# A change to a kernel

A Trainium2 kernel in raw Bass. Each change is traced through the code before it is run; then its result is given, and at the end why.

## The inputs

From the reference program:

~~~python
D_MODEL = 1024
BATCH = 1
SEQ = 256
DEPTH = 2
CHUNK = 64
Q_BLOCK = 128
N_MIXERS = 3
N_HEADS = 16
HEAD_DIM = D_MODEL // N_HEADS
INNER = N_HEADS * HEAD_DIM
IDX_HEADS = 8
IDX_DIM = 64
TOPK_MAX = 256
DIFF_HEADS = N_HEADS // 2
DIFF_DIM = HEAD_DIM
ROPE_THETA = 10000.0
LN_EPS = 1e-5
RMS_EPS = 1e-5
ALPHA = (2.0 * DEPTH) ** 0.25
BETA = (8.0 * DEPTH) ** -0.25
A_IN = 4 * INNER + IDX_HEADS * IDX_DIM + IDX_HEADS + IDX_DIM
B_IN = 4 * INNER
C_IN = 4 * INNER
N_MEM = 256
GRID_W = 64
EPS = 1e-6
FOURIER_GROUPS = 4
FOURIER_GROUP_DIM = D_MODEL // 8
FOURIER_WIDTH = FOURIER_GROUPS * FOURIER_GROUP_DIM
NA_HEADS = 4
NA_HEAD_DIM = D_MODEL // 8
NA_WIDTH = NA_HEADS * NA_HEAD_DIM
NA_KH = 8
NA_KW = 16
AB_IN_WIDTH = FOURIER_WIDTH + 3 * NA_WIDTH
AB_OUT_WIDTH = FOURIER_WIDTH + NA_WIDTH
CONV_WIDTH = 3
XA_HEADS = 4
XA_HEAD_DIM = D_MODEL // XA_HEADS
D_FF = 2 * D_MODEL
N_EVEN = (DEPTH + 1) // 2
N_ODD = DEPTH // 2
_drawn_inputs = setup_inputs
def setup_inputs(seed=0):
    out = dict(first_inputs(seed))
    for name, value in second_inputs(seed + 1).items():
        if name != "x":
            out[name + "_2"] = value
    return out
def setup_inputs(seed=0):
    import zlib
    import numpy as np
    out = dict(_drawn_inputs(seed))
    spreads = {}
    factors = {'rpb_2': 8.0, 'xa_norm_g_2': 3.354, 'ffn_conv_b_2': 3.534}
    for name, (base, spread) in spreads.items():
        noise = np.random.default_rng([zlib.crc32(name.encode()), seed]).standard_normal(out[name].shape)
        drawn = base * np.exp(spread * noise) if base else spread * noise
        out[name] = __import__('jax').numpy.asarray(drawn.astype(out[name].dtype))
    for name, factor in factors.items():
        out[name] = (out[name] * factor).astype(out[name].dtype)
    return out
~~~

## The kernel

This version passes the check below. Parts that the changes do not touch are left out, as marked.

~~~python
import math
from contextlib import ExitStack
import numpy as np
import concourse.bass as bass
from concourse import mybir
F32 = mybir.dt.float32
F32R = mybir.dt.float32r
ALU = mybir.AluOpType
ACT = mybir.ActivationFunctionType
P = 128
D = 1024
S = 256
# ... lines 13 to 18 left out
NH = D // HD
# ... lines 20 to 31 left out
                  ("fconv0", 48), ("fconv1", 48), ("fbias0", 16), ("fbias1", 16)):
    VEC[_name] = _at
    _at += _n
NVEC = _at
CST = {}
_at = 0
for _name, _n in (("ident", 128), ("cos", 128), ("sin", 128), ("adm", 512), ("beforeneg", 384),
                  ("tri", 128), ("colneg", 256)):
    CST[_name] = (_at, _at + _n)
    _at += _n
NCST = _at
WARM_UP = 16
class Phase:
    pass
def schedule():
    phases, at, count = {}, 0, {"act": 0, "dve": 0}
    order = []
    def add(name, chunks, reader, outs=None, deep=1, wide=False, apart=False):
        nonlocal at
        p = Phase()
        p.name, p.n0, p.n, p.deep, p.reader = name, at, chunks, deep, reader
        p.outs = outs if outs is not None else chunks // deep
        p.base = count[reader]
        p.end = p.base + p.outs
        count[reader] += p.outs
        p.wide, p.apart = wide, apart
        p.prev = order[-1] if order else None
        p.before = order[-2] if len(order) >= 2 else None
        p.pair = 0 if p.prev is None else p.prev.pair if p.prev.apart else 2 - p.prev.pair
        at += chunks
        phases[name] = p
        order.append(p)
    add("qi", 2, "act", wide=True)
    add("qa", 4, "act", wide=True)
    add("ka", 4, "act", wide=True)
    add("ga", 4, "act")
    add("va", 4, "act", wide=True)
    add("attA", 0, "dve", 8)
    add("oa", 4, "dve")
    add("kx0", 4, "dve")
    add("gb", 4, "act")
    add("vb", 4, "act", wide=True)
    add("qkb", 8, "act")
    add("attB", 0, "dve", 8)
    add("ob", 4, "dve")
    add("kx1", 4, "dve")
    add("zf", 2, "act", wide=True)
    add("qn", 2, "dve", apart=True)
    add("kn", 2, "dve", apart=True)
    add("vn", 2, "act", wide=True)
    add("fourier", 0, "dve", 4)
    add("attN", 0, "dve", 4)
    add("oab", 4, "dve")
    for l in "01":
        if l == "1":
            add("cb", 4, "dve", apart=True)
            add("cc", 4, "dve", apart=True)
            add("cu", 4, "dve")
# ... lines 90 to 96 stand in the diff
        add("fg" + l, 8, "dve")
        if l == "0":
            add("fd0", 8, "dve", apart=True, deep=2)
        else:
            add("fd1", 8, "dve", 4, wide=True)
    return phases, at
PH, NCHUNK = schedule()
HALF = KT * P
def place(p, c):
    if p.deep == 2 and c < 4:
        return c % 2, c // 2
    return c // p.deep, c % p.deep
def complete(p, c):
    return place(p, c)[1] == p.deep - 1
def bases(*uses):
    table, n = {}, 0
    for name, times in uses:
        table[name] = n
        n += times
    return table
TOKBASE = bases(("qi", 1), ("qa", 2), ("ka", 2), ("va", 2), ("vb", 2), ("zf", 1), ("vn", 1), ("vx0", 2), ("vx1", 2), ("fd1", 2))
XBASE = bases(*[(u, 4) for u in ("first", "B", "mix0", "xa0", "ffn0", "mix1", "xa1", "ffn1")])
GBASE = bases(("A", 8), ("B", 8), ("ffn0", 8), ("conv", 4), ("ffn1", 8))
YBASE = bases(("A", 8), ("B", 8), ("F", 4), ("N", 4), ("X0", 4), ("ffn0", 8), ("conv", 4), ("X1", 4), ("ffn1", 8))
UBASE = bases(("A", 16), ("N", 4), ("X0", 4), ("X1", 4))
# ... lines 122 to 128 stand in the diff
SQ = bases(*[(u, 4) for u in POW])
def build(nc, w, xt, memt, vecs, cst, wkw, dft, rpb, gain, out):
    ctx = ExitStack()
    with ctx:
        def sb(name, shape, dt=F32):
            return ctx.enter_context(nc.sbuf_tensor(name, shape, dt))
        def sem(name):
            return ctx.enter_context(nc.semaphore(name))
        raw = sb("raw", [P, RAW_SLOTS, 2, HALF])
        wh = sb("wh", [P, 2, 2, HALF], F32R)
        wl = sb("wl", [P, 2, 2, HALF], F32R)
        h = sb("h", [P, KT, S])
        xx = sb("xx", [P, 2, KT, S], F32R)
        yy = sb("yy", [P, 2, 2 * KT, S], F32R)
        xh, xl = [xx[:, q, :, :] for q in range(2)]
        yh, yl = [yy[:, q, :, :] for q in range(2)]
        qz = sb("qz", [P, NH, S])
        kt = sb("kt", [P, KT, S])
        v = sb("v", [P, 2, D])
        gt = sb("gt", [P, KT, S])
        work = sb("work", [P, 12 * 512])
        cs = sb("cs", [P, NCST])
        vec = sb("vec", [P, NVEC])
        ones = sb("ones", [P, P])
        half = sb("half", [P, 2])
        acc = sb("acc", [P, S])
        rb = sb("rb", [P, S])
        rb_m = sb("rb_m", [P, S])
        rt_m = sb("rt_m", [P, 2])
        diag = sb("diag", [P, 2, P])
        stat = sb("stat", [P, 2])
        rt = sb("rt", [P, 2])
        ssq = sb("ssq", [P, 2, 2])
        wi = sb("wi", [P, 2, IH])
        top8 = sb("top8", [P, 2, 8])
        nmax = sb("nmax", [P, 28, 2])
        esum = sb("esum", [P, 28, 2])
        erec = sb("erec", [P, 28, 2])
        banks = ctx.enter_context(nc.psum_tensor("banks", [P, 8, 512], F32))
        bank = [banks[:, i, :] for i in range(8)]
        k_scratch = nc.dram_tensor("k_scratch", [2, P, KT * S], F32, kind="Internal").ap()
        m_scratch = nc.dram_tensor("m_scratch", [2, P, KT * S], F32, kind="Internal").ap()
        def wk(i):
            return work[:, 512 * i:512 * i + 512]
        def wk3(i):
            return wk(i).rearrange("p (a b) -> p a b", a=2)
        def c_(name):
            a, b = CST[name]
            return cs[:, a:b]
        def vc(name, j):
            return vec[:, VEC[name] + j:VEC[name] + j + 1]
        def b3(i):
            return bank[i][:, :].rearrange("p (a b) -> p a b", a=2)
        ident = c_("ident")
        cosT, sinT = [c_(name).rearrange("p (t i) -> p t i", t=2) for name in ("cos", "sin")]
        adm = c_("adm").rearrange("p (a b) -> p a b", a=2)
        qi = gt
        ki = work[:, 11 * 512:11 * 512 + 256]
# ... lines 187 to 189 left out
        nabias = qz[:, 4:12, :].rearrange("p (h t) s -> p h t s", t=2)
        def nabias_of(a):
            return nabias[:, a, :, :].rearrange("p t s -> p (t s)")
        u_tok = qz[:, 12:16, :].rearrange("p a b -> p (a b)").rearrange("p (t n) -> p t n", t=2)
# ... lines 194 to 215 left out
        FIRST_HALF, B_EARLY = 5, 11
        third = [qz[:, 12 + 2 * i:14 + 2 * i, :].rearrange("p a b -> p (a b)") for i in range(2)]
# ... lines 218 to 228 left out
        def apart(p, o):
# ... lines 230 to 314 left out
        def _(pe):
            def enter(p):
                if p.prev is not None and p.prev.apart:
# ... lines 318 to 320 left out
            def project(name, operand, ready=None, hooks={}, tile0=0):
# ... lines 322 to 325 left out
                def round_(i, first, hooks=hooks, ready=ready, last=False):
                    for c in range(per):
                        apart = p.apart and not (last and p.deep > 1 and c >= p.deep)
# ... lines 329 to 332 left out
                        if p.apart:
                            b = banks[:, p.pair ^ 2 * o:, :]
                            if first and o and eighths == 0:
                                pe.wait_ge(evac[p.prev.reader], p.prev.end)
                        k0 = eighths * KT
                        early = ready if o == 0 else None
                        if eighths == 0 and not first:
                            pe.wait_ge(evac[p.reader], 2 * i + (p.base + o - 1))
                        def product(k, q, j):
                            kk, part = tile0 + k0 + k, slice(j * P, j * P + P)
                            o_, w_ = (oh, oh, ol)[q], (wh, wl, wh)[q]
                            weights = w_[:, slot, j, k * P:k * P + P]
                            both_open = p.deep > 1 or ready is not None and c == 0
                            if p.apart:
                                at = slice(S, 2 * S) if q == 2 and apart else slice(0, S)
                                return pe.matmul(b[:, j, at], weights, o_[:, kk, :], start=k0 + k == 0 and q == 0,
                                                 stop=k0 + k == KT * p.deep - 1 and q == 2, skip_group_check=True)
                            return pe.matmul(b[:, j, :], weights, o_[:, kk, :],
                                             start=k0 + k == 0 and q == 0 and (j == 0 or not both_open),
                                             stop=k0 + k == KT * p.deep - 1 and q == 2, skip_group_check=both_open)
                        def apart_product(k, j):
                            pe.matmul(b[:, j, :], wh[:, slot, j, k * P:k * P + P], operand[:, :, tile0 + k0 + k, :],
                                      start=k0 + k == 0, stop=False, skip_group_check=True)
                            return pe.matmul(b[:, j, 0:S], wl[:, slot, j, k * P:k * P + P], oh[:, tile0 + k0 + k, :],
                                             start=False, stop=k0 + k == KT * p.deep - 1, skip_group_check=True)
                        def split_wait(j):
                            pe.wait_ge(lo_ready, 2 * n + (j + 1))
                        def steps(j, tiles):
                            if early:
                                for k in tiles:
                                    if j == 0:
                                        pe.wait_ge(*early(k0 + k)[0])
                                    for q in range(2):
                                        product(k, q, j)
                            for k in tiles:
                                if early and j == 0:
                                    pe.wait_ge(*early(k0 + k)[1])
                                if apart and not early:
                                    mm = apart_product(k, j)
                                else:
                                    for q in range(2 if early else 0, 3):
                                        mm = product(k, q, j)
                                if k == KT - 1:
                                    mm.then_inc(w_used, 1)
                                if hooks and (per * i + c, j, k) in hooks:
                                    hooks[per * i + c, j, k]()
                        if early:
                            for tiles in (range(KT - 2), range(KT - 2, KT)):
                                for j in range(2):
                                    if tiles[0] == 0:
                                        split_wait(j)
                                    steps(j, tiles)
                        else:
                            for j in range(2):
                                split_wait(j)
                                steps(j, range(KT))
                rounds = p.n // per
                if p.apart:
                    round_(0, True)
                    if rounds > 2:
                        with pe.Fori(1, rounds - 1) as i:
                            round_(i, False, {}, None)
                    if rounds > 1:
                        round_(rounds - 1, False, {}, None, last=True)
                elif hooks or p.base < 2:
                    once = rounds if rounds < 3 else 1 + max(c for c, _, _ in hooks) // per
                    for i in range(once):
                        round_(i, i == 0)
                    if once < rounds:
                        with pe.Fori(once, rounds) as i:
                            round_(i, False, {})
                elif rounds == 1:
                    round_(0, True)
                else:
                    with pe.Fori(0, rounds) as i:
                        round_(i, False)
            def project_tokens(name, oh, ol, ready=None, hooks={}, tile0=0, order=(0, 1, 2)):
                p = PH[name]
                enter(p)
                for c in range(p.n):
                    n = p.n0 + c
                    slot = n % 2
                    for half in range(2):
                        early = ready is not None and c < 2
                        if early:
                            hi_, lo_ = ready(4 * c + 2 * half)
                            pe.wait_ge(*hi_)
                            pe.wait_ge(hi_ready, 2 * n + half + 1)
                        else:
                            pe.wait_ge(lo_ready, 2 * n + half + 1)
                        def product(t, e, q, last):
                            k = 4 * (c % 2) + 2 * half + e
                            mm = pe.matmul(bank[p.pair + t][:, :], (oh, oh, ol)[q][:, tile0 + k, t * P:t * P + P],
                                           (wh, wl, wh)[q][:, slot, half, e * 2 * CW:(e + 1) * 2 * CW],
                                           start=k == 0 and q == 0, stop=k == KT - 1 and last, skip_group_check=True)
                            if last and e == 1:
                                if t == 1:
                                    mm.then_inc(w_used, 1)
                                elif half == 1 and c % 2 == 1:
                                    mm.then_inc(tok_full, 1)
                        def free(t):
                            if c >= 2 and c % 2 == 0 and half == 0:
                                pe.wait_ge(evac[p.reader], p.base + c - 1 + t)
                        if early:
                            for q in order:
                                if q == 1:
                                    pe.wait_ge(lo_ready, 2 * n + half + 1)
                                if q == 2:
                                    pe.wait_ge(*lo_)
                                for t in range(2):
                                    for e in range(2):
                                        product(t, e, q, q == order[-1])
                        for t in range(2):
                            if not early:
                                free(t)
                                for e in range(2):
                                    for q in range(3):
                                        product(t, e, q, q == 2)
                            if (c, half, t) in hooks:
                                hooks[c, half, t]()
            def turn_stream(t):
                if t:
                    pe.wait_ge(h_kept, t)
                else:
                    pe.wait_ge(t_evac, UBASE["X1"] + 4)
                    pe.wait_ge(dve_evac, PH["ox1"].end)
# ... lines 459 to 502 left out
            def y_ready(key, low, base, tiles):
                return lambda k: ((y_hi, YBASE[key] + k // tiles + 1), (low, base + k // tiles + 1))
# ... lines 505 to 507 left out
            def scores(name, a):
# ... lines 509 to 511 left out
                if name[0] == "X":
                    pe.wait_ge(dve_evac, PH["qx" + name[1]].base + a + 1)
                for t in range(2):
                    part = slice(t * P, t * P + P)
                    if name == "N":
                        ops = [(qz[:, a, part], kt[:, a, :])]
                    else:
                        ops = [(qz[:, 2 * a + j, part], kt[:, 2 * a + j, :]) for j in range(2)]
# ... lines 520 to 522 left out
            def score_pair(*heads):
# ... lines 524 to 526 left out
                for t in range(2):
                    for a in heads:
                        r = slice(HD * (a % 2), HD * (a % 2) + HD)
                        mm = pe.matmul(logit_bank("A", a)[:, NEAR[t]], qz[r, a // 2, t * P:t * P + P],
# ... lines 531 to 630 left out
            project_tokens("qi", xh, xl, x_ready("first"), order=(0, 2, 1),
                           hooks={(1, i // 2, i % 2): then((indexer_keys, i // 2, half_k[i % 2])) for i in range(4)})
            project_tokens("qa", xh, xl, hooks={
# ... lines 634 to 637 left out
            project_tokens("ka", xh, xl, hooks={
# ... lines 639 to 642 left out
            project("ga", xx, hooks={(1, 0, 2): then((turn_unit, 8)), (1, 1, 3): then((turn_unit, 9)),
# ... lines 644 to 651 left out
            project_tokens("va", xh, xl, hooks={
# ... lines 653 to 659 left out
            project("kx0", yy, tile0=KT, hooks=layer_norm_hooks("0"))
# ... lines 661 to 663 left out
            def z_scores(*heads):
# ... lines 665 to 670 left out
                for late in range(2):
                    for a in heads:
                        b, r = logit_bank("B", a), slice(HD * (a % 2), HD * (a % 2) + HD)
                        if late:
                            pe.matmul(b[:, S:S + P], kt[r, a // 2, LATE], qz[r, a // 2, LATE],
                                      start=True, stop=True).then_inc(z_full, 1)
                        else:
                            pe.matmul(b[:, 0:S], kt[r, a // 2, 0:P], qz[r, a // 2, :], start=True, stop=True)
# ... lines 679 to 700 left out
            hooks = {(2, 0, 7): lambda: z_scores(0, 1)}
            for t in range(B_EARLY):
                c, j = divmod(FIRST_HALF + t, 2)
                if t % 2:
                    late = divmod(FIRST_HALF + t + 1, 2)
                    hooks[late + (0,)] = lambda t=t: z_scores(t + 1, t + 2)
                if t >= 2:
                    hooks[c, j, 1] = lambda t=t: z_sums(t - 2)
                if t >= 5:
                    hooks[c, j, 3] = lambda t=t: z_values(t - 5)
            assert B_EARLY % 2 and FIRST_HALF + B_EARLY == 2 * PH["qkb"].n
            project("qkb", xx, hooks=hooks)
# ... lines 713 to 719 left out
            project("kx1", yy, tile0=KT, hooks=layer_norm_hooks("1"))
            project_tokens("zf", xh, xl, x_ready("mix0"), {(0, 1, 1): lambda: stats("mix0"), (1, 1, 0): lambda: bcast("mix0")})
            project("qn", xx)
            project("kn", xx)
            project_tokens("vn", xh, xl)
            pe.wait_ge(dve_evac, PH["kn"].end)
# ... lines 726 to 754 left out
            for l in "01":
                if l == "1":
                    project("cb", xx, x_ready("mix1"), hooks=norm_hooks("mix1"))
                    project("cc", xx)
# ... lines 759 to 763 left out
                def first_scores(a, l=l):
                    if a == 0:
                        pe.wait_ge(k_back, 16 * int(l) + 16)
                        pe.wait_ge(rb_ready, RBS["xa" + l] + 1)
                    scores("X" + l, a)
                project("qx" + l, xx, x_ready("xa" + l),
                        hooks={**norm_hooks("xa" + l), (2, 1, 3): lambda: first_scores(0),
                               (3, 1, 3): lambda: first_scores(1)})
                pa = PH["attX" + l]
                soft_attention("X" + l, 4,
                               lambda a, b: [(b3(b)[:, j, :], slice(CW * a + P * j, CW * a + P * j + P)) for j in range(2)],
                               1, pa, "vx" + l)
                project("ox" + l, yy, y_ready("X" + l, dve_evac, pa.base, 2))
                project("fu" + l, xx, x_ready("ffn" + l), hooks=norm_hooks("ffn" + l))
# ... lines 778 to 780 left out
                else:
                    project("fg1", xx, hooks={(0, 1, 2): lambda: turn_stream(0), (1, 1, 2): lambda: turn_stream(1)})
                    project_last(y_ready("ffn1", g_lo, GBASE["ffn1"], 2))
        @block.scalar
        def _(act):
# ... lines 786 to 797 left out
            def chunks(name, evacuate=None, split=0, last=None, hold=False, skip=0, between={}, low=None):
                p = PH[name]
                for c in range(p.n):
                    n = p.n0 + c
                    for j in range(2):
                        if c == p.n - 1 and j == 1 and last is not None:
                            last()
                        if 2 * c + j >= split and not (hold and 2 * c + j == 2 * p.n - 1):
                            hi(2 * n + 3 + j)
                        if (c, j) in between:
                            between[c, j]()
                    if low is not None:
                        act.wait_ge(w_used, 2 * n + 2)
                        act.activation(low[:, 2 * c:2 * c + 2, :], apart(p, c)[1], ACT.Copy).then_inc(low_out, 1)
                    if p.wide and evacuate is not None:
                        if c % 2 and c // 2 >= skip:
                            for t in range(2):
                                if t == 0:
                                    act.wait_ge(tok_full, TOKBASE[name] + c // 2 + 1)
                                else:
                                    act.wait_ge(w_used, 2 * n + 2)
                                evacuate(c // 2, t, bank[p.pair + t][:, :])
                    elif c % p.deep == p.deep - 1 and evacuate is not None:
                        if p.reader == "act":
                            act.wait_ge(w_used, 2 * n + 2)
                        evacuate(c // p.deep, b3(p.pair + c // p.deep % 2))
# ... lines 824 to 860 left out
            def spreading(name):
                def f(c, b):
                    if c == 0:
                        spread(name)
                return f
# ... lines 866 to 868 left out
            def exponentials(name, t):
                u = UBASE[name] + t
                held = 5 if name == "A" else 3
                if t >= held:
                    act.wait_ge(t_full, u - held + 1)
                for q in range(2):
                    act.wait_ge(s_read, 2 * u + q + 1)
                    act.activation(probs(name, t)[:, rows(name)[q]], wk(t % 2)[:, rows(name)[q]], ACT.Exp,
                                   bias=nmax[:, u, q:q + 1], scale=-1.0,
                                   accum_out=esum[:, u, q:q + 1]).then_inc(e_done, 1)
# ... lines 879 to 884 left out
            def soft_attention(name, heads, high, lag, start=1):
                copies = depth(name)[1]
                for t in range(start, heads + lag):
                    if copies <= t < heads + copies:
                        turned_out(name, t - copies)
                    if t < heads:
                        exponentials(name, t)
# ... lines 892 to 923 left out
            chunks("qa", units(2), between={(1, 0): keep_indexer, (1, 1): memory_in, (2, 0): lambda: relu(0),
                                            (2, 1): lambda: relu(1), (3, 0): lambda: (relu(2), rope_keep(5, qz[:, 0:4, :])),
                                            (3, 1): lambda: relu(3)})
            chunks("ka", units(6), between={(0, 0): lambda: relu(4), (0, 1): lambda: relu(5),
                                            (1, 0): lambda: (relu(6), rope_keep(7, qz[:, 4:8, :])), (1, 1): lambda: relu(7),
# ... lines 929 to 948 left out
            chunks("ga", ga, between={(0, 0): lambda: rope_keep(9, kt[:, 0:4, :]),
                                      (2, 0): lambda: rope_keep(11, kt[:, 4:8, :])})
            act.wait_ge(sq_ready, SQ["mem"] + 4)
            chunks("va", va, hold=True, between={
                (0, 1): lambda: spread("mem", rb_m), (1, 1): lambda: exponentials("A", 0),
                (2, 0): lambda: exponentials("A", 1), (2, 1): lambda: exponentials("A", 2),
                (3, 0): lambda: exponentials("A", 3), (3, 1): lambda: (exponentials("A", 4), turned_out("A", 0))})
# ... lines 956 to 995 left out
            def q_scaled(c, b):
                act.activation(qz[:, 2 * c:2 * c + 2, :], b, ACT.Copy, scale=HD ** -0.5).then_inc(act_evac, 1)
# ... lines 998 to 1027 left out
            chunks("qkb", queries_keys, hold=True,
                   between={divmod(FIRST_HALF + t, 2): lambda t=t: z_step(t) for t in range(B_EARLY)})
# ... lines 1030 to 1046 left out
            chunks("qn", low=qz)
            act.wait_ge(k_saved, 32)
            chunks("kn", low=kt)
            chunks("vn", scaled_tokens(v), hold=True)
            for t in range(2):
                exponentials("N", t)
# ... lines 1053 to 1086 left out
            def last():
# ... lines 1088 to 1117 left out
                                                 bias=vc("fbias" + l, m))
                        else:
                            ins = act.activation(cv[:, j, :], cp[:, j, 1:S + 1], ACT.Copy, scale=vc(taps, tiles + m))
                    ins.then_inc(centre_ready, 1)
                def gelu(c):
                    if not l:
                        return
                    act.wait_ge(cv_ready, CBASE[key] + c + 1)
                    if c >= 2:
                        act.wait_ge(pf_ready, CBASE[key] + c - 1)
                    act.activation(wk(5 + c % 2), wk(3 + c % 2), ACT.Gelu).then_inc(ge_ready, 1)
                def high(c):
                    act.wait_ge(pf_ready, CBASE[key] + c + 1)
                    act.activation(yh[:, 2 * c:2 * c + 2, :], wk3(7 + c % 2), ACT.Copy).then_inc(y_hi, 1)
                for c in range(p.n + 1):
                    n = p.n0 + c
                    hi(2 * n + 3)
                    if l == "1" and c in (1, 2):
                        stream_turned(c - 1)
                    if c == p.n and not l:
                        hi(2 * n + 4)
                    if c >= 1:
                        centre(c - 1)
                    if c < p.n:
                        hi(2 * n + 4)
                    if c >= 1:
                        gelu(c - 1)
                    if c >= 2:
                        high(c - 2)
                    if c == p.n and l:
                        high(c - 1)
                    if c == p.n:
                        hi(2 * n + (4 if l else 5))
                if meanwhile is not None:
                    meanwhile()
                if not l:
                    high(p.n - 1)
            for l in "01":
                if l == "1":
                    fd = PH["fd0"]
                    act.wait_ge(w_used, 2 * (fd.n0 + fd.n))
                    act.wait_ge(m_saved, 32)
                    for part, y_ in enumerate((yh, yl)):
                        act.dma_start(y_[:, KT:, :].bitcast(F32).rearrange("p k s -> p (k s)"),
                                      m_scratch[part]).then_inc(m_back, 16)
                    act.dma_start(gain_row, gain).then_inc(gain_in, 16)
                    chunks("cb", spreading("mix1"), low=qz)
                    chunks("cc", low=kt)
                    def first_memory_values():
                        for t in range(2):
                            if t == 0:
                                act.wait_ge(tok_full, TOKBASE["vx1"] + 1)
                            else:
                                act.wait_ge(w_used, 2 * (PH["vx1"].n0 + 1) + 2)
                            memory_values(0, t, bank[PH["vx1"].pair + t][:, :])
                    products("conv", "cu", meanwhile=first_memory_values)
                    act.wait_ge(gate_in, 4)
                    act.dma_start(kt[:, :, :].rearrange("p k s -> p (k s)"), k_scratch[1]).then_inc(k_back, 16)
                    chunks("vx1", memory_values, split=3, skip=1)
# ... lines 1177 to 1184 stand in the diff
                products("ffn" + l, "fg" + l, l)
                if l == "0":
                    residual("fd0", "mix1", "mix1", split=2)
                else:
                    last()
        @block.vector
        def _(dve):
            chain = Chain(dve, chain_dve)
            def both(*instructions):
                for ins in instructions:
                    chain.n += 1
                    ins.then_inc(chain_dve, 1)
                dve.wait_ge(chain_dve, chain.n)
            def lo(h_):
                if h_ >= 2 * NCHUNK:
                    return
                n, j = divmod(h_, 2)
                dve.wait_ge(hi_ready, h_ + 1)
                dve.tensor_tensor(wl[:, n % 2, j, :], raw[:, n % RAW_SLOTS, j, :],
                                  wh[:, n % 2, j, :].bitcast(F32), ALU.subtract).then_inc(lo_ready, 1)
            def chunks(name, evacuate=None, between=None, split=0, middle=None, hold=False, after=None):
                p = PH[name]
                for c in range(p.n):
                    n = p.n0 + c
                    for j in range(2):
                        if j == 1 and middle is not None:
                            middle(c)
                        if 2 * c + j >= split and not (hold and 2 * c + j == 2 * p.n - 1):
                            lo(2 * n + 3 + j)
                        if after is not None:
                            after(c, j)
                    if c % p.deep == p.deep - 1 and evacuate is not None:
                        dve.wait_ge(w_used, 2 * n + 2)
                        evacuate(c // p.deep, apart(p, c) if p.apart else b3(p.pair + c // p.deep % 2))
                    if between is not None:
                        between(c)
            def rotated(src, dst, cos, sin, heads, done):
                if done:
                    dve.wait_ge(rope_done, done)
                a, b = [wk(i)[:, 0:heads * HD].rearrange("p (h i) -> p h i", i=HD) for i in range(2)]
                both(dve.tensor_tensor(a, src, cos, ALU.mult), dve.tensor_tensor(b, src, sin, ALU.mult))
                for q in range(2):
                    to, frm = slice(32 * q, 32 * q + 32), slice(32 - 32 * q, 64 - 32 * q)
                    ins = dst(a[:, :, to], b[:, :, frm], to)
                ins.then_inc(rope_done, 1)
            def rotate(u):
                if u == 0:
                    dve.wait_ge(const_in, 32)
                dve.wait_ge(act_evac, u + 1)
                if u >= 2:
                    dve.wait_ge(rope_turned, unit_done(u - 2))
                if u == 3:
                    dve.wait_ge(rope_turned, 3)
                out = wk(2 + u % 2).rearrange("p (h i) -> p h i", i=HD)
                def table(a):
                    return a[:, u % 2, :].unsqueeze(1).broadcast_to([P, 8, HD])
                rotated(wk(4 + u % 2).rearrange("p (h i) -> p h i", i=HD),
                        lambda a, b, to: dve.tensor_tensor(out[:, :, to], a, b, ALU.add), table(cosT), table(sinT), 8,
# ... lines 1243 to 1249 left out
                def add(a, b, to):
                    for d in range(2):
                        ins = dve.tensor_tensor(out[:, :, d, to], a, b, ALU.add)
                    return ins
# ... lines 1254 to 1273 left out
            def residual(name, use, gain, alpha=None, split=0):
                p = PH[name]
                for c in range(p.n):
# ... lines 1277 to 1282 left out
                    if complete(p, c):
# ... lines 1284 to 1286 left out
                        if p.apart:
                            parts = apart(p, o)[0:1 if o == p.outs - 1 else 2]
# ... lines 1289 to 1395 left out
            chunks("ga", between=memory_low, after=in_order({
# ... lines 1397 to 1399 left out
            chunks("va", hold=True, after=in_order({
# ... lines 1401 to 1466 left out
            chunks("qkb", hold=True, after=in_order({divmod(FIRST_HALF + t, 2): [(z_step, t)] for t in range(B_EARLY)}))
# ... lines 1468 to 1477 left out
            def times_rb(dst, name=None, low=None):
                def f(c, b):
                    if c == 0 and name is not None:
                        dve.wait_ge(rb_ready, RBS[name] + 1)
                    d = dst[:, 2 * c:2 * c + 2, :]
                    if low is not None:
                        dve.wait_ge(low_out, LBASE[low] + c + 1)
                        chain(dve.tensor_tensor(d, b[0], d, ALU.add))
                        b = d
                    dve.tensor_tensor(d, b, rb[:, :].unsqueeze(1).broadcast_to([P, 2, S]), ALU.mult).then_inc(dve_evac, 1)
                return f
            lo(2 * PH["zf"].n0 + 3)
            inverse_rms("mix0", RMS_EPS)
            chunks("zf", between=bias, split=1)
            chunks("qn", times_rb(qz, "mix0", low="qn"), between=lambda c: bias(2 + c))
            dve.wait_ge(k_saved, 32)
            chunks("kn", times_rb(kt, low="kn"))
            chunks("vn", hold=True)
# ... lines 1496 to 1526 left out
            def last_product(key, c, ready, count, a):
# ... lines 1528 to 1530 left out
                dve.tensor_tensor(wk3(7 + c % 2), a, qz[:, 2 * c:2 * c + 2, :], ALU.mult).then_inc(pf_ready, 1)
# ... lines 1532 to 1558 left out
            def last():
                p = PH["fd1"]
                def cols(b):
                    return slice(2 * CW * b, 2 * CW * b + 2 * CW)
                def add_up(b, t):
                    if t == 0:
                        dve.wait_ge(tok_full, TOKBASE["fd1"] + b + 1)
                    else:
                        dve.wait_ge(w_used, 2 * (p.n0 + 4 * b + 3) + 2)
                    dve.tensor_tensor(z_tok[:, t, cols(b)], bank[(p.pair ^ 2 * b) + t][:, :], z_tok[:, t, cols(b)],
                                      ALU.add).then_inc(dve_evac, 1)
                def with_gain(b, t):
                    dve.wait_ge(dve_evac, p.base + 2 * b + t + 1)
                    dve.tensor_tensor(out_tok[:, t, cols(b)], z_tok[:, t, cols(b)], gain_row[:, cols(b)],
                                      ALU.mult).then_inc(chain_dve, 1)
                    chain.n += 1
                def mean_square(t):
                    dve.wait_ge(ssq_ready, 3 + t)
                    dve.scalar_tensor_tensor(stat[:, t:t + 1], ssq[:, t, 0:1], RMS_EPS, ssq[:, t, 1:2], ALU.add,
                                             ALU.add).then_inc(fin_stat, 1)
                for c in range(p.n):
                    for j in range(2):
                        if 2 * c + j >= 2:
                            lo(2 * (p.n0 + c) + 3 + j)
                    if c == 3:
                        dve.wait_ge(h_kept, 2)
                        dve.wait_ge(gain_in, 16)
                        for t in range(2):
                            add_up(0, t)
                            with_gain(0, t)
                add_up(1, 0)
                with_gain(1, 0)
                add_up(1, 1)
                mean_square(0)
                with_gain(1, 1)
                mean_square(1)
                for t in range(2):
                    dve.wait_ge(fin_pow, t + 1)
                    dve.wait_ge(chain_dve, chain.n)
                    dve.tensor_scalar(out_tok[:, t, cols(1)], out_tok[:, t, cols(1)], rt[:, t:t + 1], None,
                                      ALU.mult).then_inc(fin_dve, 1)
            for l in "01":
                if l == "1":
                    lo(2 * PH["cb"].n0 + 3)
                    inverse_rms("mix1", RMS_EPS)
                    chunks("cb", times_rb(qz, "mix1", low="cb"), split=1)
                    chunks("cc", times_rb(kt, low="cc"))
                    def scaled(c, b):
                        if c >= 2:
                            dve.wait_ge(gate_in, c - 1)
                        dve.tensor_tensor(wk3(5 + c % 2), b, rb[:, :].unsqueeze(1).broadcast_to([P, 2, S]),
                                          ALU.mult).then_inc(dve_evac, 1)
                    convolved("cu", "conv", scaled, "conv_c", 8)
                    chunks("vx1", split=3)
                    residual("oc", "xa1", "xa1")
                else:
                    chunks("vx0")
                lo(2 * PH["qx" + l].n0 + 3)
# ... lines 1617 to 1623 stand in the diff
                    if c == 3:
                        normalise("X" + l, 0)
                        logits("X" + l, 1, zeros, XA_SCALE)
                chunks("qx" + l, queries, middle=second_logits, split=1, hold=True)
                soft_attention("X" + l, 4, lambda a: zeros, XA_SCALE, plain_low("X" + l, 2, 0), 4)
                residual("ox" + l, "ffn" + l, "ffn" + l)
                lo(2 * PH["fu" + l].n0 + 3)
                inverse_rms("ffn" + l, RMS_EPS)
                chunks("fu" + l, times_rb(qz, "ffn" + l, low="fu" + l), split=1)
                dve.wait_ge(padded, 4 + 4 * int(l))
                def gate_chunk(c, b):
                    dve.tensor_tensor(cpad[c % 2][:, :, 1:S + 1], b, rb[:, :].unsqueeze(1).broadcast_to([P, 2, S]),
                                      ALU.mult).then_inc(dve_evac, 1)
                convolved("fg" + l, "ffn" + l, gate_chunk, "fconv" + l, 16)
                if l == "0":
                    residual("fd0", "mix1", "mix1", split=2)
                else:
                    last()
        @block.gpsimd
        def _(pool):
            chain = Chain(pool, chain_pool)
            pool.memset(ones[:, :], 1.0).then_inc(filled, 1)
            pool.memset(half[:, :], -0.5).then_inc(filled, 1)
            def sum_up(name, source):
                for c in range(4):
                    part = source(c)
                    if c == 0:
                        pool.tensor_tensor(acc[:, :], part[:, 0, :], part[:, 1, :], ALU.add).then_inc(acc_done, 1)
                    else:
                        pool.wait_ge(acc_done, ACC[name] + c)
                        chain(pool.tensor_tensor(acc[:, :], acc[:, :], part[:, 0, :], ALU.add))
                        pool.tensor_tensor(acc[:, :], acc[:, :], part[:, 1, :], ALU.add).then_inc(acc_done, 1)
            def squares(name):
                def source(c):
                    pool.wait_ge(sq_ready, SQ[name] + c + 1)
                    return wk3(10 + c % 2)
                return source
            def stream(name):
                def source(c):
                    pool.wait_ge(dve_evac, PH[name].base + c + 1)
                    return h[:, 2 * c:2 * c + 2, :]
                return source
            def power(name):
                pool.wait_ge(st_read, POW[name] + 1)
                dst = rt_m if name == "mem" else rt
                pool.tensor_tensor(dst[:, :], stat[:, :], half[:, :], ALU.pow).then_inc(st_pow, 1)
            def norm(name):
                sum_up(name, squares(name))
                power(name)
            def gated_parts(key, g):
                pool.wait_ge(dve_evac, PH["att" + key].base + g + 1)
                pool.tensor_copy(yh[:, g, :], wk(10 + g % 2)[:, 0:S]).then_inc(y_hi, 1)
                pool.wait_ge(y_hi, YBASE[key] + g + 1)
                pool.tensor_tensor(yl[:, g, :], wk(10 + g % 2)[:, 0:S], yh[:, g, :].bitcast(F32),
                                   ALU.subtract).then_inc(g_lo, 1)
            def product(key, c, a, b):
                if c >= 2:
                    pool.wait_ge(g_lo, GBASE[key] + c - 1)
# ... lines 1682 to 1686 left out
            def ffn_products(key):
                for c in range(8):
                    if c < 7:
                        pool.wait_ge(ge_ready, GEBASE[key] + c + 1)
                        product(key, c, wk3(5 + c % 2), qz[:, 2 * c:2 * c + 2, :])
# ... lines 1692 to 1716 left out
            for c in range(5):
# ... lines 1718 to 1723 left out
                if c >= 1:
                    a = c - 1
                    pool.wait_ge(cv_ready, CBASE["conv"] + a + 1)
                    product("conv", a, wk3(3 + a % 2), qz[:, 2 * a:2 * a + 2, :])
# ... lines 1728 to 1751 left out
    before = np.concatenate([p[:, None] < s[None, :], p[:, None] < p[None, :]], 1)
# ... lines 1753 to 1772 left out
def kernel(**inputs):
# ... lines 1774 to 1787 left out
    chunks = wide(wa, IQ, IQ + 512) + wide(wa, 0, 2 * D) + cols(wa, 3 * D, 4 * D) + wide(wa, 2 * D, 3 * D)
# ... lines 1789 to 1811 left out
    for l in range(2):
# ... lines 1813 to 1815 left out
        put(f"xa{l}", x["xa_norm_g_2"][l])
# ... lines 1817 to 1834 left out
~~~

## The check

Each version is built for the chip and then run in the instruction-level simulator with its race detector on. The run must end, and the outputs must be finite and agree with the reference within bounds. A version can fail by a data race, a semaphore race, a deadlock, NaN or inf, wrong values, a read of memory that it has not written, or a refusal by the build. The simulator fills memory that was never written with NaN and refuses most reads of bytes that still belong to an earlier tile.

## Change 1, to the kernel above

~~~diff
--- before.py
+++ after.py
@@ -90,7 +90,7 @@
         add("vx" + l, 4, "act", wide=True)
         if l == "1":
             add("oc", 4, "dve")
-        add("qx" + l, 4, "dve")
+        add("qx" + l, 4, "dve", apart=True)
         add("attX" + l, 0, "dve", 4)
         add("ox" + l, 4, "dve")
         add("fu" + l, 8, "dve", apart=True)
@@ -122,7 +122,7 @@
 OBASE = bases(("A", 16), ("B", 16), ("F", 4), ("N", 4), ("X0", 4), ("X1", 4))
 CBASE = bases(("ffn0", 8), ("conv", 4), ("ffn1", 8))
 GEBASE = bases(("ffn0", 8), ("ffn1", 8))
-LBASE = bases(("qn", 2), ("kn", 2), ("fu0", 8), ("cb", 4), ("cc", 4), ("fu1", 8))
+LBASE = bases(("qn", 2), ("kn", 2), ("qx0", 4), ("fu0", 8), ("cb", 4), ("cc", 4), ("qx1", 4), ("fu1", 8))
 ACC = bases(*[(u, 4) for u in ("mem", "mean0", "var0", "mean1", "var1", "mix0", "xa0", "ffn0", "mix1", "xa1", "ffn1")])
 POW = bases(*[(u, 1) for u in ("mem", "var0", "var1", "mix0", "xa0", "ffn0", "mix1", "xa1", "ffn1")])
 RBS = bases(*[(u, 1) for u in ("mem", "mix0", "xa0", "ffn0", "mix1", "xa1", "ffn1")])
@@ -1177,8 +1177,8 @@
                     residual("oc", "xa1", "xa1")
                 else:
                     chunks("vx0", memory_values)
-                chunks("qx" + l, spreading("xa" + l), hold=True)
-                exponentials("X" + l, 0)
+                chunks("qx" + l, spreading("xa" + l), hold=True, low=qz,
+                       between={(3, 1): lambda: exponentials("X" + l, 0)})
                 soft_attention("X" + l, 4, plain_high("X" + l, 4, 2, 0), 4)
                 residual("ox" + l, "ffn" + l, "ffn" + l)
                 chunks("fu" + l, spreading("ffn" + l), low=qz)
@@ -1617,7 +1617,7 @@
                 inverse_rms("xa" + l, RMS_EPS)
                 dve.wait_ge(zero_ready, 1)
                 def queries(c, b, l=l):
-                    times_rb(qz, "xa" + l)(c, b)
+                    times_rb(qz, "xa" + l, low="qx" + l)(c, b)
                     if c == 2:
                         logits("X" + l, 0, zeros, XA_SCALE)
                 def second_logits(c, l=l):
~~~

### Trace

1. The hunks in order.
   - `add("qx" + l, ...)` gains `apart=True`. This moves qx to the four-bank layout (`p.pair` and `p.pair ^ 2`), gives attX the pair of qx, and selects the `if p.apart:` branch of PE `project`.
   - `LBASE` gains `("qx0", 4)` and `("qx1", 4)`, which shifts the later bases on `low_out`.
   - The scalar `chunks("qx" + l, ...)` gains `low=qz`, and `exponentials("X" + l, 0)` moves into `between` at (3, 1).
   - Vector `queries` passes `low="qx" + l`.
   - The PE call `project("qx" + l, ...)` is not in the diff.

2. `low_out` counts. The low users in scalar program order are qn 2, kn 2, qx0 4, fu0 8, cb 4, cc 4, qx1 4, fu1 8. The new bases are 0, 2, 4, 8, 16, 20, 24, 28. Vector waits `LBASE[low] + c + 1`: for qx0, 5 to 8; for qx1, 25 to 28. Scalar increments once per chunk in that order, so the numbers agree.

3. New operands. Scalar writes `low[:, 2 * c:2 * c + 2, :]` of qz from `apart(p, c)[1]` after `w_used >= 2 * n + 2`. Vector then runs `chain(dve.tensor_tensor(d, b[0], d, ALU.add))`, one PSUM input plus one SBUF input, which is legal: the Trainium skill allows at most one PSUM tensor input to a Vector instruction. qz is written by scalar before vector reads it, and the `low_out` wait orders the two. The body of `apart(p, o)` is left out.

4. Does the move of `exponentials` trap scalar before chunk 3's low copy? At c=3, j=1 scalar waits `s_read` for head 0. Vector raises that from `logits("X" + l, 0, ...)`, called in `queries` at c == 2, which needs only low copy 2. Scalar has issued that copy already. No cycle arises here, provided head 0's scores are produced.

5. Who produces head 0's scores? The PE call gives hooks `{**norm_hooks("xa" + l), (2, 1, 3): lambda: first_scores(0), (3, 1, 3): lambda: first_scores(1)}`. A hook fires through `if hooks and (per * i + c, j, k) in hooks`. The definition of `per` is left out, but `pe.wait_ge(evac[p.reader], 2 * i + (p.base + o - 1))` counts two outputs per round, so with `deep` 1 `per` is 2.
   For qx, `p.n` = 4 and `rounds` = 2.

6. The rounds by hand.
   - Before the change qx was not apart and its hooks were non-empty: `once = rounds if rounds < 3`, so `round_(0, True)` and `round_(1, False)` both used the default hooks. Keys (2, 1, 3) and (3, 1, 3) were met in round 1.
   - Now `if p.apart:` runs `round_(0, True)`, covering chunks 0 and 1 with the hooks.
   - `rounds > 2` is false, so there is no Fori.
   - `round_(rounds - 1, False, {}, None, last=True)` covers chunks 2 and 3 with `hooks={}`. The test is false at every k, so neither `first_scores` call is ever issued.

7. Is there another caller? `first_scores` is local to this loop and named only in those hooks. The earlier apart users with hooks, cb and fu, pass only `norm_hooks`, so nothing there shows late hooks being served in an apart phase. The PE `soft_attention` body is left out. The passing version already issued heads 0 and 1 through the hooks, and that later call is unchanged, so it has no cause to supply them.

8. Consequence. Vector's `logits("X0", 0)` at c == 2 expects head 0's score completion, and `second_logits` at c == 3 expects head 1's. PE leaves qx two score groups short. If PE's later `scores` waits for a logit bank to be read, it waits on vector while vector waits on PE, at once. If head 2's scores go out first (their wait `dve_evac >= base + 3` is met by chunk 2's evacuation), their increment could satisfy vector's earlier count, yet four heads would still yield two groups and the last `logits` would starve. The gating lines 509-511 are left out, so the exact stopping point is not shown.

9. A side effect: `first_scores(0)` also held `pe.wait_ge(k_back, 16 * int(l) + 16)` and the `rb_ready` wait. With those gone, a later `scores("X0", 2)` reading kt might be unordered with the reload of kt. That is possible only if PE gets that far.

10. Weighing. The counts, operands and moved exponentials close on the printed lines. The dropped hooks are certain on every schedule, first in layer 0's cross attention, and leave a missing semaphore increment. A race on kt is the lesser alternative. The forecast is a hang at `logits` of X0, with vector, scalar and PE waiting on one another.

Verdict before the run: it deadlocks (chance of passing: 3 in 100).

### Result

The version deadlocked.

~~~text
DeadlockException: Deadlock detected!
simulate(): machine quiescent with 30 timeline(s) still parked — deadlock:
  core 0 I-10062: parked on SemWait { wait: SyncWait { sync_type: semaphore, id: 151, ant_name: Some("o_full"), wait_mode: sem_ge_imm, wait_value: Some(44), wait_reg: None }, receive_overhead_ns: 8 }
  core 0 I-10262: parked on SemWait { wait: SyncWait { sync_type: semaphore, id: 120, ant_name: Some("lo_ready"), wait_mode: sem_ge_reg, wait_value: None, wait_reg: Some("SP_tmp_91") }, receive_overhead_ns: 0 }
  core 0 I-3342: parked on SemWait { wait: SyncWait { sync_type: semaphore, id: 146, ant_name: Some("s_read"), wait_mode: sem_ge_imm, wait_value: Some(42), wait_reg: None }, receive_overhead_ns: 12 }
  core 0 I-7149: parked on SemWait { wait: SyncWait { sync_type: semaphore, id: 146, ant_name: Some("s_read"), wait_mode: sem_ge_imm, wait_value: Some(41), wait_reg: None }, receive_overhead_ns: 8 }
[cut]
~~~

## Trying a fix

Step 6 found it. Scalar's wait in `exponentials("X0", 0)` is `2 * u + q + 1` with `UBASE["X0"]` 20, hence `s_read` 41, one of the parked waits. The message is cut. The last apart round must receive the phase's hooks, so that both `first_scores` calls are issued.

~~~diff
--- before.py
+++ after.py
@@ -394,5 +394,5 @@
                             round_(i, False, {}, None)
                     if rounds > 1:
-                        round_(rounds - 1, False, {}, None, last=True)
+                        round_(rounds - 1, False, hooks, None, last=True)
                 elif hooks or p.base < 2:
                     once = rounds if rounds < 3 else 1 + max(c for c, _, _ in hooks) // per
~~~

Round 1 is unrolled, so keys (2, 1, 3) and (3, 1, 3) match once each, and head 0's exponentials, which `normalise` needs, come before chunk 3's low copy. Other apart phases pass only norm hooks, which already worked without the last round. The risk is hidden: attX now shares banks with an apart qx, and the waits of `soft_attention` and the place of the logit banks are left out. Passing is more likely than not. Chance of passing: 77 in 100.

The patched version passed the check.

The pass confirms that restoring the hooks to the last round cures the fault and clears both forecast risks in simulation; the patched version was not run on a chip. It gives up no part of the change. `round_(i, False, {}, None)` in the `Fori` would still drop a hook keyed to a middle round of a longer apart phase. The forecast guessed at left-out lines for `normalise` and for the call of fd0.

## Why change 1 failed

A hook is issued while the code is built, and only in a round whose dictionary holds its key. Before the change qx took the branch `elif hooks or p.base < 2:`, where `once = rounds if rounds < 3` gave both rounds the default hooks. On a chip the same instructions would be missing; the Trainium skill's page on debugging hangs lists unsatisfiable semaphore waits as a cause, so a chip would hang too (not run).

The trace in hindsight. The verdict was right, and steps 5 and 6 decided it. Step 4 made its finding depend on head 0's scores being produced, which is where the fault lay. Steps 2 to 4 are borne out by the patched version, which keeps those counts, operands and the moved exponentials and passes. Step 8 left the stopping point open; the parked `s_read` 41 matches scalar's first wait for X0. Of the printed waits only the one on `lo_ready` carries a register name that points to an engine, `SP_tmp_91`, and the message is cut, so where vector stopped, and the mutual wait that step 10 forecast, are not shown. The race on kt of step 9 was not reported in the run that deadlocked; the patched version issues `first_scores(0)` with its `k_back` wait again.

To carry over. When a phase is switched to another loop branch, check each hook key its caller registers against the rounds in which that branch really passes the hooks, and ask which waits elsewhere depend on the hooks that drop out.
